# A change to a kernel

A Trainium2 kernel in Tile. Each change is traced through the code before it is run; then its result is given, and at the end why.

## The inputs

From the reference program:

~~~python
D_MODEL = 1024
BATCH = 1
SEQ = 512
DEPTH = 2
GRID_W = 64
CTX_LEN = 256
N_EVEN = (DEPTH + 1) // 2
N_ODD = DEPTH // 2
N_MOD = 6
D_FF = 4 * D_MODEL
HEAD_DIM = D_MODEL // 16
MLA_HEADS = 8
MLA_NOPE = HEAD_DIM
MLA_ROPE = HEAD_DIM // 2
MLA_V = HEAD_DIM
MLA_Q_LORA = 3 * D_MODEL // 8
MLA_KV_LORA = D_MODEL // 4
GQA_HEADS = 8
GQA_KV_HEADS = 2
GQA_DIM = HEAD_DIM
ATTN_PARTS = (MLA_Q_LORA, MLA_KV_LORA, MLA_ROPE,
              GQA_HEADS * GQA_DIM, GQA_KV_HEADS * GQA_DIM, GQA_KV_HEADS * GQA_DIM)
ATTN_IN = sum(ATTN_PARTS)
ATTN_SPLITS = tuple(sum(ATTN_PARTS[:i + 1]) for i in range(len(ATTN_PARTS) - 1))
MIX_WIDTH = MLA_HEADS * MLA_V + GQA_HEADS * GQA_DIM
ROPE_THETA = 10000.0
Q_BLOCK = 128
HYENA_ORDER = 2
HYENA_SHORT = 3
HYENA_BANDS = 8
HYENA_EMB = 1 + 2 * HYENA_BANDS
HYENA_FILTER_HIDDEN = 64
HYENA_FAST_DECAY = 0.3
HYENA_SLOW_DECAY = 1.5
HYENA_TARGET = 1e-2
EPS = 1e-6
kernel_name = "hybrid_mla_gqa_hyena_dit"
F32 = jnp.float32
~~~

The reference program's inputs, by name, type and shape:

~~~text
x: float32 [1, 512, 1024]
c: float32 [1, 1024]
ctx: float32 [1, 256, 1024]
c_ctx: float32 [1024]
w_mod: float32 [2, 1024, 6144]
b_mod: float32 [2, 6144]
norm1_g: float32 [2, 1024]
norm2_g: float32 [2, 1024]
mlp_w1: float32 [2, 1024, 4096]
mlp_w2: float32 [2, 4096, 1024]
a_w_in: float32 [1, 1024, 1440]
a_q_a_g: float32 [1, 384]
a_w_q_b: float32 [1, 384, 768]
a_kv_a_g: float32 [1, 256]
a_w_kv_b: float32 [1, 256, 1024]
a_q_norm_g: float32 [1, 64]
a_k_norm_g: float32 [1, 64]
a_w_out: float32 [1, 1024, 1024]
h_w_in: float32 [1, 1024, 3072]
h_conv_w: float32 [1, 3, 3072]
h_conv_b: float32 [1, 3072]
h_f_w1: float32 [1, 17, 64]
h_f_b1: float32 [1, 64]
h_f_w2: float32 [1, 64, 64]
h_f_b2: float32 [1, 64]
h_f_w3: float32 [1, 64, 64]
h_f_b3: float32 [1, 64]
h_f_freq: float32 [1, 3, 64]
h_f_w4: float32 [1, 64, 4096]
h_skip: float32 [1, 2, 1024]
h_w_out: float32 [1, 1024, 1024]
final_g: float32 [1024]
~~~

## The kernel

This version passes the check below. Parts that the changes do not touch are left out, as marked.

~~~python
import math
from contextlib import ExitStack
import numpy as np
import concourse.bass as bass
import concourse.tile as tile
from concourse import mybir
F32 = mybir.dt.float32
F32R = mybir.dt.float32r
AF = mybir.ActivationFunctionType
ALU = mybir.AluOpType
AX = mybir.AxisListType
P = 128
D, S, C, FF = 1024, 512, 256, 4096
L = S + C
KD = D // P
EPS = 1e-6
QL, KVL, RP, HD = 384, 256, 32, 64
NH = 8
SC_MLA = 1.0 / math.sqrt(96.0)
SC_GQA = 1.0 / math.sqrt(64.0)
MAGIC = 12582912.0
TWO_PI_HI = 6.28125
TWO_PI_LO = 2.0 * math.pi - TWO_PI_HI
HALVES = (slice(0, 256), slice(256, 512))
class Split:
    def __init__(self, hi, lo):
        self.hi, self.lo = hi, lo
    def __getitem__(self, key):
        return Split(self.hi[key], self.lo[key])
class Alias:
    def __init__(self, pool, names):
        self.pool, self.names = pool, names
    def tile(self, shape, dtype, name):
        slot, bufs = self.names[name]
        return self.pool.tile(shape, dtype, name=slot, bufs=bufs)
def f(ap):
    return ap.bitcast(F32)
class Kernel:
    def __init__(self, tc, a, out, dbg=None):
        self.tc, self.nc, self.a, self.out, self.dbg = tc, tc.nc, a, out, dbg or {}
        self.bg = []
    def dump(self, name, ap):
        if name in self.dbg:
            self.nc.sync.dma_start(out=self.dbg[name], in_=ap)
    def rows(self, ap):
        return ap[0].rearrange("(b p o) d -> o b p d", b=2, o=2)
    def tick(self, n=1):
        for _ in range(n):
            while self.bg:
                try:
                    next(self.bg[0])
                    break
                except StopIteration:
                    self.bg.pop(0)
    def zip_bg(self, *lists):
        qs = [list(q) for q in lists]
        while any(qs):
            for q in qs:
                while q:
                    try:
                        next(q[0])
                        break
                    except StopIteration:
                        q.pop(0)
            yield
    def drain(self):
        while self.bg:
            self.tick()
    def mm3(self, ps, w, x, first, last):
        mm = self.nc.tensor.matmul
        mm(ps, w.hi, x.hi, start=first, stop=False)
        mm(ps, w.hi, x.lo, start=False, stop=False)
        mm(ps, w.lo, x.hi, start=False, stop=last)
    def big(self):
        return self.psA.tile([P, 2, 512], F32, name="big")
    def cv(self):
        return self.psB.tile([P, 512], F32, name="cv", bufs=5)
    def sm(self):
        return self.psB.tile([P, 512], F32, name="sm")
    def split_w(self, r3, wp=None):
        nc = self.nc
        wp = wp or self.wp
        kt, n = r3.shape[1], r3.shape[2]
        hi = wp.tile([P, kt, n], F32R, name="whi")
        lo = wp.tile([P, kt, n], F32R, name="wlo")
        nc.scalar.copy(hi, r3)
        nc.vector.tensor_tensor(out=lo, in0=r3, in1=f(hi), op=ALU.subtract)
        return Split(hi, lo)
    def fetch(self, src, kt, n):
        raw = self.wp.tile([P, kt, n], F32, name="wraw")
        self.nc.sync.dma_start(out=raw, in_=src.rearrange("(k p) n -> p k n", p=P))
        return raw
    def weights(self, srcs, kt):
        raw = self.fetch(srcs[0], kt, srcs[0].shape[1])
        for i, src in enumerate(srcs):
            cur, n = raw, src.shape[1]
            if i + 1 < len(srcs):
                raw = self.fetch(srcs[i + 1], kt, srcs[i + 1].shape[1])
            yield [self.split_w(cur[:, :, m:min(m + P, n)]) for m in range(0, n, P)]
    def weight(self, src, kt, n, wps=(None, None)):
        raw = self.fetch(src, kt, n)
        return [self.split_w(raw[:, :, m:min(m + P, n)], wps[m // P]) for m in range(0, n, P)]
    def weight_heads(self, src, kt, heads, e0, en, per):
        raw = self.wp.tile([P, kt, heads, en], F32, name="wraw")
        v = src.rearrange("(k p) (h e) -> p k h e", p=P, e=per)
        for k in range(kt):
            self.nc.sync.dma_start(out=raw[:, k], in_=v[:, k, :, e0:e0 + en])
        return self.split_w(raw.rearrange("p k h e -> p k (h e)"))
    def split_to(self, dst, src, act=True, lo_eng=None):
        nc = self.nc
        if act:
            nc.scalar.copy(dst.hi, src)
        else:
            nc.vector.tensor_copy(dst.hi, src)
        (lo_eng or nc.vector).tensor_tensor(out=dst.lo, in0=src, in1=f(dst.hi), op=ALU.subtract)
    def newton(self, y, v, t, eng=None):
        V = self.nc.vector
        (eng or V).tensor_tensor(out=t, in0=y, in1=y, op=ALU.mult)
        V.scalar_tensor_tensor(out=t, in0=t, scalar=-0.5, in1=v, op0=ALU.mult, op1=ALU.mult)
        V.scalar_tensor_tensor(out=y, in0=t, scalar=1.5, in1=y, op0=ALU.add, op1=ALU.mult)
    def rsqrt_bcast(self, pool, ps, n, inv_n, tag, tmp=None):
        nc = self.nc
        y = pool.tile([P, n], F32, name=tag + "y")
        v = pool.tile([P, n], F32, name=tag + "v")
        t = pool.tile([P, n], F32, name=tmp or tag + "t")
        nc.scalar.activation(out=y, in_=ps, func=AF.Abs_reciprocal_sqrt, bias=self.epsc, scale=inv_n)
        nc.vector.tensor_scalar(out=v, in0=ps, scalar1=inv_n, scalar2=EPS, op0=ALU.mult, op1=ALU.add)
        self.newton(y, v, t)
        return y
    def constants(self):
        nc, a = self.nc, self.a
        cp = self.const
        cst = cp.tile([P, a["k_cst"].shape[1]], F32, name="cst")
# ... lines 134 to 138 left out
        self.ones = cp.tile([P, P], F32, name="ones")
        nc.vector.memset(self.ones, 1.0)
        self.epsc = cp.tile([P, 1], F32, name="epsc")
        nc.vector.memset(self.epsc, EPS)
        self.epsc2 = cp.tile([P, 1], F32, name="epsc2")
    def conditioning(self, tp):
        nc, a = self.nc, self.a
        rows = lambda ap: ap.rearrange("(n p) -> n p", p=P)
        r = tp.tile([16, P], F32, name="crow")
# ... lines 148 to 152 left out
        cc = self.const.tile([P, 16], F32, name="silu")
# ... lines 154 to 156 left out
    def vectors(self, tp):
# ... lines 158 to 160 left out
        A = tp.tile([P, P], F32, name="vA")
        B = tp.tile([P, P], F32, name="vB")
        Cv = tp.tile([32, P], F32, name="vC")
# ... lines 164 to 175 left out
        for i, nm in enumerate(("h_f_b1", "h_f_b2", "h_f_b3")):
# ... lines 177 to 182 left out
        self.Acol = cp.tile([P, P], F32, name="Acol")
        self.Bcol = cp.tile([P, P], F32, name="Bcol")
        self.Ccol = cp.tile([P, 8], F32, name="Ccol")
# ... lines 186 to 192 left out
        B_ = self.Bcol
# ... lines 194 to 201 left out
    def mod_start(self, tp):
        nc, a = self.nc, self.a
        ps = [self.sm() for _ in range(4)]
        self.xnT = tp.tile([P, KD, L], F32, name="xnT")
        xs = []
        for k in range(KD):
            w = tp.tile([P, 2048], F32, name="wm", bufs=3)
            nc.sync.dma_start(out=w, in_=a["w_mod"][0, k * P:(k + 1) * P, 0:2048])
            if 1 <= k < 7:
                xt = tp.tile([P, D], F32, name="n0x", bufs=3)
                t = k - 1
                src = self.rows(a["x"])[t // 2, t % 2] if t < 4 else a["ctx"][0, (t - 4) * P:(t - 3) * P]
                nc.sync.dma_start(out=xt, in_=src)
                xs.append(xt)
# ... lines 216 to 221 left out
    def norm0(self, tp, t, xt):
        nc = self.nc
        xn = tp.tile([P, D], F32, name="n0n", bufs=2)
        st = tp.tile([P, 4], F32, name="n0s", bufs=2)
# ... lines 226 to 231 left out
        for src, dst in ((xt, self.xT), (xn, self.xnT)):
# ... lines 233 to 238 left out
            if src is xt:
                nc.scalar.copy(o, ps)
            else:
                nc.vector.tensor_copy(o, ps)
    def mod_finish(self, tp):
        nc, ps, cp = self.nc, self.mod_ps, self.const
        rows = []
        for n in range(4):
            row = tp.tile([2, 512], F32, name=f"modrow{n}")
            if n % 2:
                nc.vector.tensor_copy(row, ps[n][0:2])
            else:
                nc.scalar.copy(row, ps[n][0:2])
            rows.append(row)
# ... lines 253 to 258 left out
        for v in range(2):
            t = cp.tile([P, 16], F32, name=f"shsc{v}")
# ... lines 261 to 263 left out
            self.shsc.append(t)
    def modulate0(self, h, v, cols):
        nc = self.nc
        for k in range(KD):
            sh, g = self.shsc[v][:, k:k + 1], self.shsc[v][:, 8 + k:9 + k]
            x = self.xnT[:, k, cols]
            nc.vector.tensor_scalar(out=x, in0=x, scalar1=g, scalar2=sh, op0=ALU.mult, op1=ALU.add)
            self.split_to(h[:, k], x)
    def mod_chunks(self, l, ms, res):
        nc, a = self.nc, self.a
        nm = len(ms)
        out = self.const.tile([P, nm, 8], F32, name=f"mod{l}_{ms[0]}")
        for i, m in enumerate(ms):
            res[m] = out[:, i]
        def gen():
            mb = self.mod_bufs
            R = self.modp.tile([P, 4, 32], F32, name="modR", bufs=1)
            for i, m in enumerate(ms):
                acc = self.modp.tile([P, 1024], F32, name="modacc", bufs=1)
                for k in range(KD):
                    w = self.modp.tile([P, 1024], F32, name="modw", bufs=mb)
                    nc.sync.dma_start(out=w, in_=a["w_mod"][l, k * P:(k + 1) * P, m * D:(m + 1) * D])
                    s = self.silu[:, k:k + 1]
                    if l == 0:
                        nc.scalar.activation(out=w if k else acc, in_=w, func=AF.Identity, scale=s)
                        if k:
                            nc.gpsimd.tensor_tensor(out=acc, in0=acc, in1=w, op=ALU.add)
                    elif k == 0:
                        nc.vector.tensor_scalar(out=acc, in0=w, scalar1=s, scalar2=None, op0=ALU.mult)
                    else:
                        nc.vector.scalar_tensor_tensor(out=acc, in0=w, scalar=s, in1=acc, op0=ALU.mult, op1=ALU.add)
                    yield
                tr = self.modp.tile([P, 1024], F32, name="modw", bufs=mb)
# ... lines 297 to 305 left out
            for i, m in enumerate(ms):
                nc.vector.tensor_tensor(out=out[:, i], in0=o[:, i], in1=self.bmod(l, m), op=ALU.add)
                if m in (1, 4):
                    self.fold_gain(out[:, i], self.n1g(l) if m == 1 else self.n2g(l))
            yield
        return gen()
    def fold_gain(self, sc, g):
        self.nc.vector.scalar_tensor_tensor(out=sc, in0=sc, scalar=1.0, in1=g, op0=ALU.add, op1=ALU.mult)
    def inv_rms(self, np_, cols):
        nc = self.nc
        n = cols.stop - cols.start
        ps = self.sm()[:, 0:n]
        acc = np_.tile([P, n], F32, name="nacc")
        for k in range(KD):
            s = acc if k == 0 else np_.tile([P, n], F32, name="nsq")
            nc.scalar.activation(out=s, in_=self.xT[:, k, cols], func=AF.Square)
            if 0 < k < KD - 1:
                nc.vector.tensor_tensor(out=acc, in0=acc, in1=s, op=ALU.add)
# ... lines 324 to 326 left out
    def normT(self, np_, h, gcol, shcol, cols):
        nc = self.nc
        R = self.inv_rms(np_, cols)
        n = cols.stop - cols.start
        for k in range(KD):
            t = np_.tile([P, n], F32, name="nxr")
            u = np_.tile([P, n], F32, name="nu")
            nc.vector.scalar_tensor_tensor(out=t, in0=self.xT[:, k, cols], scalar=gcol[:, k:k + 1], in1=R,
                                           op0=ALU.mult, op1=ALU.mult)
            nc.scalar.activation(out=h.hi[:, k, cols], in_=t, func=AF.Identity, bias=shcol[:, k:k + 1])
            if k % 2:
                nc.scalar.activation(out=u, in_=t, func=AF.Identity, bias=shcol[:, k:k + 1])
            else:
                nc.vector.tensor_scalar(out=u, in0=t, scalar1=shcol[:, k:k + 1], scalar2=None, op0=ALU.add)
            nc.vector.tensor_tensor(out=h.lo[:, k, cols], in0=u, in1=f(h.hi[:, k, cols]), op=ALU.subtract)
    def new_h(self, hp):
        return Split(hp.tile([P, KD, S], F32R, name="h_hi"), hp.tile([P, KD, S], F32R, name="h_lo"))
    def rope(self, pool, out, src, cos, sin, mask, tag):
        nc = self.nc
        sh = pool.tile(list(src.shape), F32, name=tag + "sh")
        b = pool.tile(list(src.shape), F32, name=tag + "b")
        nc.vector.stream_shuffle(sh, src, mask)
        nc.gpsimd.tensor_tensor(out=b, in0=src, in1=cos, op=ALU.mult)
        nc.vector.tensor_tensor(out=sh, in0=sh, in1=sin, op=ALU.mult)
        nc.gpsimd.tensor_tensor(out=out, in0=sh, in1=b, op=ALU.add)
    def row_scale(self, ip, tp, ps, n, scale):
        nc = self.nc
        row = tp.tile([8, S], F32, name="srow")[0:n]
# ... lines 355 to 358 left out
        y = ip.tile([P, 4 * n], F32, name=f"qry{n}")
        v, t_ = (tp.tile([P, 32], F32, name=nm)[:, 0:4 * n] for nm in ("qrv", "qrt"))
# ... lines 361 to 365 left out
    def attn_in(self, hl, hc, w0, gp, ip, tp):
        nc, a = self.nc, self.a
        w_in = a["a_w_in"][0]
        rt = tp.tile([P, 2, S], F32, name="ropet")
# ... lines 370 to 374 left out
        def block_done(fn=None):
            while later:
                later.pop(0)()
            if fn:
                later.append(fn)
            next(hidden, None)
            self.tick(3)
        def proj(ps, w, mn=P):
            for k in range(KD):
                self.mm3(ps[0:mn, 0, :], w[:, k], hl[:, k], k == 0, k == KD - 1)
            for k in range(KD):
                self.mm3(ps[0:mn, 1, 0:C], w[:, k], hc[:, k], k == 0, k == KD - 1)
# ... lines 387 to 390 left out
        for c in range(2):
            w = w0 if c == 0 else next(ws)
            if c == 0:
                p2 = [self.sm(), self.sm()]
# ... lines 395 to 397 left out
            for m in range(2):
                j = 2 * c + m
                ps = p2[m] if c == 0 else self.sm()
                for k in range(KD):
                    if c:
                        self.mm3(ps, w[m][:, k], hl[:, k], k == 0, k == KD - 1)
                s = tp.tile([P, S], F32, name="sqS")
                nc.scalar.activation(out=s, in_=ps, func=AF.Square)
                q0 = tp.tile([P, S], F32, name="gq0")
                nc.scalar.activation(out=q0, in_=ps, func=AF.Identity, scale=self.Ccol[:, 6:7])
                block_done(lambda j=j, s=s: nc.tensor.matmul(pss[0:8], self.ind[:, j, 0:8], s, start=(j == 0), stop=(j == 3)))
                q = gp.tile([P, S], F32, name=f"gq{j}")
# ... lines 410 to 416 left out
        gk = tp.tile([P, L], F32, name="prj", bufs=3)
# ... lines 418 to 420 left out
        gvT = tp.tile([P, L], F32, name="prj", bufs=3)
        nc.scalar.copy(gvT, flat(psv))
        sq = tp.tile([P, L], F32, name="sqL")
# ... lines 424 to 429 left out
        R = self.rsqrt_bcast(tp, flat(pr), L, 1.0 / HD, "r", "sqL")
# ... lines 431 to 435 left out
        for g in range(2):
            st = Split(gp.tile([P, L], F32R, name=f"gK{g}hi"), gp.tile([P, L], F32R, name=f"gK{g}lo"))
            o, x = slice(64 * g, 64 * g + 64), slice(64 - 64 * g, 128 - 64 * g)
            nc.scalar.copy(st.hi[o], gk[o])
            nc.vector.tensor_tensor(out=st.lo[o], in0=gk[o], in1=f(st.hi[o]), op=ALU.subtract)
# ... lines 441 to 443 left out
        self.gV = ip.tile([P, 6, 2, P], F32R, name="gV")
# ... lines 445 to 455 left out
        for m in range(2):
            ps = self.big()
            proj(ps, w[m])
            t = tp.tile([P, L], F32, name="prj", bufs=3)
            nc.scalar.copy(t, flat(ps))
            sq = tp.tile([P, L], F32, name="sqL")
            nc.scalar.activation(out=sq, in_=t, func=AF.Square)
            def stat(m=m, sq=sq):
                for b, n in ((0, S), (1, C)):
                    nc.tensor.matmul(prs[:, b, 0:n], self.ones, sq[:, b * S:b * S + n], start=(m == 0), stop=(m == 1))
# ... lines 466 to 471 left out
        R = self.rsqrt_bcast(tp, flat(prs), L, 1.0 / KVL, "r", "sqL")
        self.ckv = Split(ip.tile([P, 2, L], F32R, name="ckvhi"), ip.tile([P, 2, L], F32R, name="ckvlo"))
# ... lines 474 to 477 left out
        rt = tp.tile([P, 2, S], F32, name="ropet")
        nc.sync.dma_start(out=rt, in_=a["k_rope"][:, 2:4])
        kr = tp.tile([32, L], F32, name="prj", bufs=3)
        nc.scalar.copy(kr, flat(ps)[0:32])
        self.rope(tp, kr[:, 0:S], kr[:, 0:S], rt[0:32, 0], rt[0:32, 1], m8, "rp")
        self.kr = Split(ip.tile([32, L], F32R, name="krhi"), ip.tile([32, L], F32R, name="krlo"))
        self.split_to(self.kr, kr)
        psc = self.sm()
        self.cq = Split(ip.tile([P, 3, S], F32R, name="cqhi"), ip.tile([P, 3, S], F32R, name="cqlo"))
        for c, n in ((0, 256), (1, 128)):
            w = next(ws)
            for mm in range(n // P):
# ... lines 490 to 493 left out
                s = tp.tile([P, S], F32, name="sqS")
                nc.scalar.activation(out=s, in_=ps, func=AF.Square)
                block_done(lambda m=m, s=s: nc.tensor.matmul(psc[0:1], self.ind[:, 4 + m, 8:9], s, start=(m == 0), stop=(m == 2)))
                q0 = tp.tile([P, S], F32, name="gq0")
# ... lines 498 to 502 left out
    def score_tile(self, ap, score, scale_j, t):
# ... lines 504 to 507 left out
        sm = ap.tile([P, 4], F32, name="smx", bufs=12)
# ... lines 509 to 511 left out
        p = ap.tile([P, L], F32, name="prob", bufs=7)
# ... lines 513 to 516 left out
    def heads(self, ap, op, todo, last, bg=1):
        nc = self.nc
        def pair_steps(h, half, Ps, vsel):
# ... lines 520 to 523 left out
            def tr(i):
                pt = self.sm()
                for k2 in range(2):
                    for t in range(2):
                        nc.tensor.transpose(pt[:, 256 * k2 + t * P:256 * k2 + (t + 1) * P],
                                            Ps[t][:, (2 * i + k2) * P:(2 * i + k2 + 1) * P], self.ident)
                hi = ap.tile([P, S], F32R, name="pThi", bufs=3)
                lo = ap.tile([P, S], F32R, name="pTlo", bufs=3)
                self.split_to(Split(hi, lo), pt)
                pts.append((hi, lo))
            def pv(i):
                for k2 in range(2):
                    kt = 2 * i + k2
                    v = vsel(kt)
                    for x in pts[i]:
                        nc.tensor.matmul(po, v, x[:, 256 * k2:256 * k2 + 256],
                                         start=(kt == 0 and x is pts[i][0]), stop=(kt == 5 and x is pts[i][1]))
            for step in ("t0", "t1", "v0", None, "t2", "v1", "v2"):
                if step:
                    (tr if step[0] == "t" else pv)(int(step[1]))
                else:
                    yield
            if half == 1:
                r0 = 64 * (h % 2)
                if h % 2 == 0:
                    self.of = ap.tile([P, S], F32, name="ofull", bufs=2)
                of = self.of
                nc.scalar.copy(of[r0:r0 + 64], self.po[64:128])
                nc.vector.tensor_tensor(out=of[r0:r0 + 64], in0=self.po[0:64], in1=of[r0:r0 + 64], op=ALU.add)
                if h % 2 == 1:
                    O = Split(op.tile([P, S], F32R, name="Ohi"), op.tile([P, S], F32R, name="Olo"))
                    self.split_to(O, of, lo_eng=nc.gpsimd)
                    self.O[h // 2] = O
        def advance(g):
            if g is not None:
                next(g, None)
        for h, prepare in todo:
            score, sj, vsel = prepare()
            for half in range(2):
                back = self.pairs.pop(0) if len(self.pairs) >= 2 else None
                Ps = [self.score_tile(ap, score, sj, 2 * half)]
                advance(back)
# ... lines 566 to 574 left out
    def gqa(self, ap):
        nc = self.nc
        def prepare(h):
            j, h2, g = h // 2, h % 2, h // 4
            qs = ap.tile([P, S], F32R, name="qst", bufs=2)
            o, x = slice(64 * h2, 64 * h2 + 64), slice(64 - 64 * h2, 128 - 64 * h2)
            nc.scalar.copy(qs[o], self.gq[j][o])
            nc.vector.tensor_tensor(out=qs[x], in0=self.gq[j][o], in1=f(qs[o]), op=ALU.subtract)
            def score(s, t):
                q = qs[:, t * P:(t + 1) * P]
                for b, n in ((0, S), (1, C)):
                    sl = slice(b * S, b * S + n)
                    nc.tensor.matmul(s[:, b, 0:n], q, self.gK[g].hi[:, sl], start=True, stop=False)
                    nc.tensor.matmul(s[:, b, 0:n], q, self.gK[g].lo[:, sl], start=False, stop=True)
            return score, h, lambda kt: self.gV[:, kt, g]
        return [(8 + h, lambda h=h: prepare(h)) for h in range(NH)]
    def mla_values(self, mp, gp):
# ... lines 592 to 594 left out
        V = mp.tile([P, 6, NH, P], F32R, name="mV")
        self.mV, self.qr = V, []
        for t in range(6):
            ps = self.sm()
            tok = slice(t * P, (t + 1) * P)
            pso = ps.rearrange("p (h e) -> p h e", h=NH)
            n = 0
# ... lines 602 to 608 left out
        mrope = self.wp.tile([P, 4, S], F32, name="wraw")
        nc.sync.dma_start(out=mrope[:, 0:2], in_=a["k_rope"][:, 2:4])
        wr = self.weight_heads(w_q, 3, NH, 64, 32, 96)
        for g in range(2):
# ... lines 613 to 618 left out
            s = Split(mp.tile([P, S], F32R, name=f"qr{g}hi"), mp.tile([P, S], F32R, name=f"qr{g}lo"))
# ... lines 620 to 622 left out
    def mla(self, ap):
# ... lines 624 to 627 left out
        def prepare(h):
            j = h // 2
            if h % 2 == 0:
# ... lines 631 to 640 left out
                for h2 in range(2):
                    hh = h + h2
                    r = slice(64 * h2, 64 * h2 + 64)
                    K = Split(ap.tile([96, L], F32R, name="mKhi", bufs=2), ap.tile([96, L], F32R, name="mKlo", bufs=2))
                    Q = Split(ap.tile([96, S], F32R, name="mQhi", bufs=2), ap.tile([96, S], F32R, name="mQlo", bufs=2))
                    self.split_to(K[0:64], pkf[r])
                    self.split_to(Q[0:64], psq[r])
                    hr = slice(32 * (hh % 4), 32 * (hh % 4) + 32)
                    for dst, src in ((K.hi[64:96], self.kr.hi), (K.lo[64:96], self.kr.lo),
                                     (Q.hi[64:96], qr[hh // 4].hi[hr]), (Q.lo[64:96], qr[hh // 4].lo[hr])):
                        nc.sync.dma_start(out=f(dst), in_=f(src))
                    self.mkq[hh] = K, Q
            K, Q = self.mkq[h]
            def score(s, t):
                q = Q[:, t * P:(t + 1) * P]
                for b, n in ((0, S), (1, C)):
                    self.mm3(s[:, b, 0:n], q, K[:, b * S:b * S + n], True, True)
            return score, 8, lambda kt: V[:, kt, h]
        return [(h, lambda h=h: prepare(h)) for h in range(NH)]
    def add_proj(self, *args, **kw):
        for _ in self.add_proj_steps(*args, **kw):
            self.tick()
    def add_proj_steps(self, w_src, rows, gcol, rhs, cols=slice(0, S), kept=None):
        nc = self.nc
        kt = len(rows)
        n = cols.stop - cols.start
        for c in range(4):
            src = w_src[rows[0] * P:(rows[0] + kt) * P, 256 * c:256 * c + 256]
            w = kept[2 * c:2 * c + 2] if kept else [None, None]
            if not isinstance(w[0], Split):
                w = self.weight(src, kt, 256, w)
                if kept and kept[2 * c]:
                    kept[2 * c:2 * c + 2] = w
            for m in range(2):
                d = 2 * c + m
                ps = self.sm()[:, 0:n]
                for k in range(kt):
                    self.mm3(ps, w[m][:, k], rhs(k)[:, cols], k == 0, k == kt - 1)
                xt = self.xT[:, d, cols]
                nc.vector.scalar_tensor_tensor(out=xt, in0=ps, scalar=gcol[:, d:d + 1], in1=xt,
                                               op0=ALU.mult, op1=ALU.add)
                yield
    def project_norm_project(self, proj, norm, h, weights):
        A, B = HALVES
# ... lines 685 to 697 left out
    def mlp_up(self, l, h, mp, g, first=()):
        nc, a = self.nc, self.a
        H = []
        def act(ps):
            r = mp.tile([P, S], F32, name="mr", bufs=2)
            nc.scalar.activation(out=r, in_=ps, func=AF.Relu)
            s = mp.tile([P, S], F32, name="ms", bufs=2)
            nc.vector.scalar_tensor_tensor(out=s, in0=ps, scalar=0.0, in1=r, op0=ALU.max, op1=ALU.mult)
            hh = Split(mp.tile([P, S], F32R, name="mHhi", bufs=9), mp.tile([P, S], F32R, name="mHlo", bufs=9))
            self.split_to(hh, s)
            H.append(hh)
            self.tick()
# ... lines 710 to 719 left out
        return H
    def mlp_down(self, l, H, gcol, g, cols=slice(0, S), kept=None):
        self.add_proj(self.a["mlp_w2"][l], list(range(8 * g, 8 * g + 8)), gcol, lambda k: H[k], cols, kept)
    def sine(self, fp, ps, bcol, fcol):
        V = self.nc.vector
        y = fp.tile([P, L], F32, name="prj", bufs=3)[0:64, 0:S]
        t = fp.tile([P, L], F32, name="prj", bufs=3)[0:64, 0:S]
        V.tensor_scalar(out=y, in0=ps, scalar1=bcol, scalar2=fcol, op0=ALU.add, op1=ALU.mult)
        V.tensor_scalar(out=t, in0=y, scalar1=1.0 / (2.0 * math.pi), scalar2=MAGIC, op0=ALU.mult, op1=ALU.add)
        V.tensor_scalar(out=t, in0=t, scalar1=MAGIC, scalar2=None, op0=ALU.subtract)
        V.scalar_tensor_tensor(out=y, in0=t, scalar=-TWO_PI_HI, in1=y, op0=ALU.mult, op1=ALU.add)
        V.scalar_tensor_tensor(out=y, in0=t, scalar=-TWO_PI_LO, in1=y, op0=ALU.mult, op1=ALU.add)
        V.tensor_scalar(out=y, in0=y, scalar1=3.1415925, scalar2=-3.1415925, op0=ALU.min, op1=ALU.max)
        self.nc.scalar.activation(out=y, in_=y, func=AF.Sin)
        return y
    def load_tables(self, pool, names):
        nc, a = self.nc, self.a
        order = {"CET": 0, "SET": 1, "CO": 2, "SO": 3, "CE": 4, "SE": 5}
        res = {}
        for n in names:
            i = order[n]
            hi = pool.tile([P, 2, 256], F32R, name=n + "hi", bufs=1)
            lo = pool.tile([P, 2, 256], F32R, name=n + "lo", bufs=1)
            nc.gpsimd.dma_start(out=hi, in_=a["k_dft"][:, i, 0])
            nc.gpsimd.dma_start(out=lo, in_=a["k_dft"][:, i, 1])
            res[n] = Split(hi, lo)
        return res
    def filter_mlp(self, fp, cp):
        nc, a = self.nc, self.a
        ft = fp.tile([P, L], F32, name="prj", bufs=3)[0:17, 0:S]
        ws = fp.tile([P, L], F32, name="sqL")
# ... lines 751 to 762 left out
        self.h3 = cp.tile([P, S], F32R, name="h3st", bufs=1)
# ... lines 764 to 766 left out
    def filter_unit(self, fp, T, n, c, kdst):
        nc, a = self.nc, self.a
        ch = slice(256 * c, 256 * c + 256)
        wf = fp.tile([64, 2, 256], F32, name="w4raw", bufs=1)
        for dr in range(2):
            nc.sync.dma_start(out=wf[:, dr], in_=a["h_f_w4"][0][:, (dr * 2 + n) * D + 256 * c:(dr * 2 + n) * D + 256 * c + 256])
        win = fp.tile([P, 4, 256], F32, name="win", bufs=1)
        nc.sync.dma_start(out=win, in_=a["k_win"][:, :, ch])
        skip = fp.tile([P, 256], F32, name="skip")
        nc.scalar.dma_start(out=skip, in_=a["h_skip"][0, n:n + 1, ch].broadcast_to([P, 256]))
        eo, spl = [], []
        for i, op in enumerate((ALU.add, ALU.subtract)):
            ws = fp.tile([64, 256], F32, name="w4s")
            nc.vector.tensor_tensor(out=ws, in0=wf[:, 0], in1=wf[:, 1], op=op)
            w2 = Split(fp.tile([P, 256], F32R, name="w4hi"), fp.tile([P, 256], F32R, name="w4lo"))
# ... lines 782 to 785 left out
            e = fp.tile([P, 4, 256], F32, name=f"eo{i}", bufs=1)
            for t2 in range(2):
                ps = self.sm()
                for tt in range(2):
                    t = 2 * t2 + tt
                    par, blk = t // 2, t % 2
                    lhs = self.h3[:, 256 * blk + par:256 * blk + 256:2]
                    o = ps[:, 256 * tt:256 * tt + 256]
                    nc.tensor.matmul(o, lhs, w2.hi, start=True, stop=False)
                    nc.tensor.matmul(o, lhs, w2.lo, start=False, stop=True)
                nc.vector.tensor_tensor(out=e[:, 2 * t2:2 * t2 + 2], in0=ps.rearrange("p (t n) -> p t n", t=2),
                                        in1=win[:, 2 * t2:2 * t2 + 2], op=ALU.mult)
            eo.append(e)
            yield
        pn = self.sm()
        sq = fp.tile([P, 4, 256], F32, name="eohi", bufs=2)
        sq2 = fp.tile([P, 4, 256], F32, name="eolo", bufs=2)
# ... lines 803 to 808 left out
        v = fp.tile([P, 256], F32, name="fv")
        y = fp.tile([P, 256], F32, name="fy")
        t_ = fp.tile([P, 256], F32, name="ft")
# ... lines 812 to 818 left out
        for i in range(2):
            s = Split(fp.tile([P, 4, 256], F32R, name="eohi", bufs=2), fp.tile([P, 4, 256], F32R, name="eolo", bufs=2))
# ... lines 821 to 827 left out
        for i, (te, to) in enumerate((("CET", "CO"), ("SET", "SO"))):
            pe, po = self.sm(), self.sm()
            if i:
                yield
            for ps, tab, off in ((pe, T[te], 0), (po, T[to], 2)):
                for ft in range(2):
                    for tt in range(2):
                        self.mm3(ps[:, 256 * ft:256 * ft + 256], tab[:, tt, ft * P:(ft + 1) * P],
                                 spl[i][:, off + tt], tt == 0, tt == 1)
            ka = fp.tile([P, 2, 256], F32, name="ka")
            kb = fp.tile([P, 2, 256], F32, name="kb")
            v3 = lambda ap: ap.rearrange("p (t n) -> p t n", t=2)
            nc.vector.tensor_tensor(out=ka, in0=v3(pe), in1=yb, op=ALU.mult)
            nc.vector.tensor_tensor(out=kb, in0=v3(po), in1=yb, op=ALU.mult)
            if i == 0:
                nc.gpsimd.tensor_tensor(out=ka, in0=ka, in1=sb, op=ALU.add)
            K = fp.tile([P, 2, 512], F32, name="Kout")
            nc.gpsimd.tensor_tensor(out=v3(K[:, 0]), in0=ka, in1=kb, op=ALU.add)
            if i == 0:
                nc.gpsimd.tensor_tensor(out=v3(K[:, 1]), in0=ka, in1=kb, op=ALU.subtract)
            else:
                nc.gpsimd.tensor_tensor(out=v3(K[:, 1]), in0=kb, in1=ka, op=ALU.subtract)
            nc.sync.dma_start(out=kdst[:, 2 * i:2 * i + 2], in_=K)
    def hyena_conv(self, hp, T, u, K):
        nc = self.nc
        ps = {}
        for nm, off in (("CO", 2), ("CET", 0), ("SO", 2), ("SET", 0)):
            p = self.cv()
            for ft in range(2):
                for tt in range(2):
                    self.mm3(p[:, 256 * ft:256 * ft + 256], T[nm][:, tt, ft * P:(ft + 1) * P],
                             u[:, off + tt], tt == 0, tt == 1)
            ps[nm] = p
        tl = lambda n, b=1: hp.tile([P, 512], F32, name=n, bufs=b)
        V, G, A = nc.vector, nc.gpsimd, nc.scalar
        tt = lambda e, o, x, y, op: e.tensor_tensor(out=o, in0=x, in1=y, op=op)
        cb, sb = tl("fcb"), tl("fsb")
        A.copy(cb, ps["CO"])
        A.copy(sb, ps["SO"])
        Ur1, Ur2, Us1, Us2 = tl("Ur1"), tl("Ur2"), tl("Us1"), tl("Us2")
        tt(V, Ur1, ps["CET"], cb, ALU.add)
        tt(V, Ur2, ps["CET"], cb, ALU.subtract)
        tt(V, Us1, ps["SET"], sb, ALU.add)
        tt(V, Us2, sb, ps["SET"], ALU.subtract)
        Y = []
        for Ur, Us, kr, ks in ((Ur1, Us1, 0, 2), (Ur2, Us2, 1, 3)):
            Yr, t2 = tl("Yr%d" % kr), tl("ftmp", 2)
            tt(V, Yr, Ur, K[:, kr], ALU.mult)
            tt(G, t2, Us, K[:, ks], ALU.mult)
            tt(G, Ur, Ur, K[:, ks], ALU.mult)
            tt(V, Us, Us, K[:, kr], ALU.mult)
            tt(V, Yr, Yr, t2, ALU.subtract)
            tt(V, Ur, Ur, Us, ALU.add)
            Y.append((Yr, Ur))
        (Yr1, Ys1), (Yr2, Ys2) = Y
        res = {}
        for nm, x, y, op in (("CE", Yr1, Yr2, ALU.add), ("SE", Ys1, Ys2, ALU.subtract),
                             ("CO", Yr1, Yr2, ALU.subtract), ("SO", Ys1, Ys2, ALU.add)):
            t = tl("fcmb", 2)
            tt(G if nm in ("CO", "SO") else V, t, x, y, op)
            s = Split(hp.tile([P, 512], F32R, name="P%shi" % nm, bufs=1), hp.tile([P, 512], F32R, name="P%slo" % nm, bufs=1))
            self.split_to(s, t)
            res[nm] = s
        return res
    def hyena(self, h, zp, first, open_hp, kdram, gcol, finish):
        nc, a = self.nc, self.a
        w_in, w_out = a["h_w_in"][0], a["h_w_out"][0]
        Z, Y = {}, {}
        def shorts(c, nm, base, m, ps):
            ct = (base + 256 * c) // P + m
            t = zp.tile([P, S], F32, name="z" + nm, bufs=4 if nm == "x2" else 2)
            nc.scalar.activation(out=t, in_=ps, func=AF.Identity, bias=self.cb(ct), scale=self.cw(1, ct))
            for o0, i0, n, tap in ((1, 256, 255, 0), (0, 256, 256, 2), (256, 0, 256, 0), (256, 1, 255, 2)):
                nc.vector.scalar_tensor_tensor(out=t[:, o0:o0 + n], in0=ps[:, i0:i0 + n], scalar=self.cw(tap, ct),
                                               in1=t[:, o0:o0 + n], op0=ALU.mult, op1=ALU.add)
            Z[c][nm].append(t)
        def project(c, parts=(("v", 2048), ("x1", 0), ("x2", 1024))):
            z = Z.setdefault(c, {})
            for nm, base in parts:
                col = base + 256 * c
                w = self.weight(w_in[:, col:col + 256], KD, 256)
                z[nm] = []
                for m in range(2):
                    ps = self.sm()
                    for k in range(KD):
                        self.mm3(ps, w[m][:, k], h[:, k], k == 0, k == KD - 1)
                    shorts(c, nm, base, m, ps)
                    yield
        def chunk(c):
            z = Z[c]
            u = Split(hp.tile([P, 4, 256], F32R, name="uhi", bufs=1), hp.tile([P, 4, 256], F32R, name="ulo", bufs=1))
            x1 = hp.tile([P, 4, 256], F32, name="x1T", bufs=1)
            for nm in ("v", "x1"):
                for o in range(2):
                    ps = self.cv()
                    for tt in range(2):
                        for m in range(2):
                            nc.tensor.transpose(ps[:, 256 * tt + m * P:256 * tt + (m + 1) * P],
                                                z[nm][m][:, 256 * o + 128 * tt:256 * o + 128 * tt + 128], self.ident)
                    pv = ps.rearrange("p (t n) -> p t n", t=2)
                    if nm == "v":
                        self.split_to(u[:, 2 * o:2 * o + 2], pv)
                    else:
                        nc.scalar.copy(x1[:, 2 * o:2 * o + 2], pv)
            K = hp.tile([P, 4, 512], F32, name="Kin", bufs=1)
            nc.sync.dma_start(out=K, in_=kdram[0][c])
            yield 1
            Pm = self.hyena_conv(hp, T, u, K)
            yield 2
            u = Split(hp.tile([P, 4, 256], F32R, name="uhi", bufs=1), hp.tile([P, 4, 256], F32R, name="ulo", bufs=1))
            for o, tabs in ((0, ("CE", "SE")), (1, ("CO", "SO"))):
                ps = self.cv()
                for tt in range(2):
                    n = 0
                    for nm in tabs:
                        for ft in range(2):
                            self.mm3(ps[:, 256 * tt:256 * tt + 256], T[nm][:, ft, tt * P:(tt + 1) * P],
                                     Pm[nm][:, 256 * ft:256 * ft + 256], n == 0, n == 3)
                            n += 1
                t = hp.tile([P, 2, 256], F32, name="y1", bufs=2)
                nc.vector.tensor_tensor(out=t, in0=ps.rearrange("p (t n) -> p t n", t=2),
                                        in1=x1[:, 2 * o:2 * o + 2], op=ALU.mult)
                self.split_to(u[:, 2 * o:2 * o + 2], t)
            K = hp.tile([P, 4, 512], F32, name="Kin", bufs=1)
            nc.sync.dma_start(out=K, in_=kdram[1][c])
            yield 3
            Pm = self.hyena_conv(hp, T, u, K)
            yield 4
            for m in range(2):
                ps = self.cv()
                for o, tabs in ((0, ("CE", "SE")), (1, ("CO", "SO"))):
                    n = 0
                    for nm in tabs:
                        for ft in range(2):
                            self.mm3(ps[:, 256 * o:256 * o + 256], Pm[nm][:, 256 * ft + m * P:256 * ft + (m + 1) * P],
                                     T[nm][:, ft, :], n == 0, n == 3)
                            n += 1
                t = hp.tile([P, 2, 256], F32, name="y1", bufs=2)
                nc.vector.tensor_tensor(out=t, in0=ps.rearrange("p (o m) -> p o m", o=2), in1=z["x2"][m].rearrange("p (o m) -> p o m", o=2), op=ALU.mult)
                s = Split(hp.tile([P, S], F32R, name="yhi", bufs=4), hp.tile([P, S], F32R, name="ylo", bufs=4))
                self.split_to(s, t.rearrange("p o m -> p (o m)"))
                Y[2 * c + m] = s
        wo = lambda c, cols=slice(0, S), kept=None: self.add_proj_steps(
            w_out, list(range(2 * c - 2, 2 * c + 2)), gcol, lambda k: Y[2 * c - 2 + k], cols, kept)
        Z[0] = {"v": []}
        for m in range(2):
            shorts(0, "v", 2048, m, first[m])
        hp = open_hp()
        T = self.load_tables(hp, ("CET", "SET", "CO", "SO", "CE", "SE"))
        for _ in project(0, (("x1", 0), ("x2", 1024))):
            pass
        for c in range(4):
            other = project(c + 1) if c < 3 else wo(1)
            for n in chunk(c):
                for _ in range((0, 1, 2, 1, 2)[n] if c < 3 else (0, 0, 3, 1, 4)[n]):
                    next(other, None)
            for _ in other:
                pass
        kept = [Alias(p, {"whi": (hi, b), "wlo": (lo, b)}) for p, hi, lo, b in (
            (zp, "zv", "zx1", 2), (zp, "zv", "zx1", 2), (hp, "fcb", "fsb", 1), (hp, "Yr0", "Yr1", 1),
            *((hp, f"P{nm}hi", f"P{nm}lo", 1) for nm in ("CE", "SE", "CO", "SO")))]
        def last(hf):
            for _ in wo(3, hf, kept):
                pass
        return finish(last)
    def final(self, fp, hf):
        nc = self.nc
        o = hf // 256
        R = self.inv_rms(fp, slice(hf, hf + 256))
        xn = fp.tile([P, KD, 256], F32, name="fxn", bufs=1)
        for k in range(KD):
            nc.vector.scalar_tensor_tensor(out=xn[:, k], in0=self.xT[:, k, hf:hf + 256], scalar=self.fing(k), in1=R,
                                           op0=ALU.mult, op1=ALU.mult)
        for b in range(2):
            res = fp.tile([P, D], F32, name="fo")
            for h in range(2):
                ps = self.sm()
                for k4 in range(4):
                    nc.tensor.transpose(ps[:, k4 * P:(k4 + 1) * P], xn[:, 4 * h + k4, b * P:(b + 1) * P], self.ident)
                if h:
                    nc.scalar.copy(res[:, 512:1024], ps)
                else:
                    nc.vector.tensor_copy(res[:, 0:512], ps)
            nc.sync.dma_start(out=self.rows(self.out)[o, b], in_=res)
    def build(self, stage=99):
        tc, nc, a = self.tc, self.nc, self.a
        pool = tc.tile_pool
        with ExitStack() as es:
            E = es.enter_context
            self.const = E(pool(name="const", bufs=1))
            dram = E(pool(name="dram", bufs=1, space=bass.MemoryType.DRAM))
            self.wp = E(pool(name="wp", bufs=2))
            kd = [[dram.tile([P, 4, 512], F32, name=f"kd{n}_{c}") for c in range(4)] for n in range(2)]
            self.xT = E(pool(name="pers", bufs=1, side="right")).tile([P, KD, S], F32, name="xT")
            self.constants()
            self.O = {}
            ps_es = E(ExitStack())
            psum = lambda **kw: ps_es.enter_context(pool(space=bass.MemoryType.PSUM, **kw))
            self.psA = psum(name="psA", bufs=2)
            self.psB = psum(name="psB", bufs=4)
            with pool(name="hp0", bufs=1) as hp0:
                m0 = {}
                self.mod_bufs = 3
                mod_es = E(ExitStack())
                self.modp = mod_es.enter_context(pool(name="modp", bufs=1))
                self.bg = [self.mod_chunks(0, (2, 3, 4, 5), m0)]
                with pool(name="setup", bufs=1, side="right") as tp:
# ... lines 1035 to 1039 left out
                    hl, hc = (Split(hp0.tile([P, KD, n], F32R, name=nm + "_hi"), hp0.tile([P, KD, n], F32R, name=nm + "_lo"))
                              for nm, n in (("hl", S), ("hc", C)))
                    self.modulate0(hl, 0, slice(0, S))
                    self.modulate0(hc, 1, slice(S, L))
                if stage == 1:
                    self.dump("hl", f(hl.hi))
# ... lines 1046 to 1058 left out
            with pool(name="mp", bufs=1) as mp, pool(name="ap", bufs=1) as ap:
                wo = a["a_w_out"][0]
                with pool(name="gx", bufs=1) as gx:
                    self.bg = [self.mla_values(mp, gx)]
# ... lines 1063 to 1066 left out
                with pool(name="kq", bufs=1) as kq:
                    todo = self.mla(kq)
                    self.heads(ap, op, todo[:1], False)
                    self.heads(ap, op, [], False)
                    self.bg = [self.add_proj_steps(wo, (4, 5, 6, 7), m0[2], lambda k: self.O[4 + k])]
                    self.heads(ap, op, todo[1:], True, 2)
                    self.drain()
            ip_es.close()
            hp_es = E(ExitStack())
            hp = hp_es.enter_context(pool(name="hp", bufs=1, side="right"))
            np_es = E(ExitStack())
            wx = np_es.enter_context(pool(name="wx", bufs=2, side="right"))
            np_ = np_es.enter_context(pool(name="np", bufs=2, side="right"))
            kept = [np_es.enter_context(pool(name="kept", bufs=8, side="right"))] * 8
            nc.scalar.activation(out=self.epsc2, in_=self.epsc, func=AF.Abs_reciprocal_sqrt)
            ps_es.close()
            self.psB = psum(name="psC", bufs=8)
            h = self.new_h(hp)
            first = self.project_norm_project(
                lambda hf: self.add_proj(wo, (0, 1, 2, 3), m0[2], lambda k: self.O[k], hf, kept),
                lambda hf: self.normT(np_, h, m0[4], m0[3], hf), h,
                lambda: self.weight(a["mlp_w1"][0][:, 0:256], KD, 256, (wx, wx)))
            op_es.close()
# ... lines 1090 to 1094 left out
            with pool(name="mlp", bufs=1) as mp:
                with ExitStack() as bg_es:
                    for g in range(4):
                        H = self.mlp_up(0, h, mp, g, () if g else first)
                        if g == 0:
# ... lines 1100 to 1102 left out
                            T = self.load_tables(fp, ("CET", "SET", "CO", "SO"))
# ... lines 1104 to 1111 left out
                wx = np_es.enter_context(pool(name="wx2", bufs=2, side="right"))
                h = self.new_h(hp)
                with pool(name="np2", bufs=2) as np_, pool(name="kept", bufs=4) as kp:
                    kept = [kp] * 4 + [None] * 4
                    first = self.project_norm_project(
                        lambda hf: self.mlp_down(0, H, m0[5], 3, hf, kept),
                        lambda hf: self.normT(np_, h, m1[1], m1[0], hf), h,
                        lambda: self.weight(a["h_w_in"][0][:, 2048:2304], KD, 256, (wx, wx)))
            self.dump("xT", self.xT)
            if stage == 3:
                return
            hy_es = E(ExitStack())
            zp = hy_es.enter_context(pool(name="zp", bufs=1))
            hy = []
            def open_hy():
                np_es.close()
                ps_es.close()
                self.psB = psum(name="psD", bufs=3)
                hy.append(hy_es.enter_context(pool(name="hy", bufs=1)))
                return hy[0]
            def finish(proj):
                ps_es.close()
                self.psB = psum(name="psE", bufs=8)
                h = self.new_h(hp)
                np_ = Alias(hy[0], {"nacc": ("Ur1", 1), "nsq": ("ftmp", 2), "ny": ("Us1", 1), "nv": ("Us2", 1),
                                    "nt": ("Ur2", 1), "nxr": ("fcmb", 2), "nu": ("y1", 2)})
                wx = (Alias(hy[0], {"whi": ("uhi", 1), "wlo": ("ulo", 1)}),
                      Alias(hy[0], {"whi": ("x1T", 1), "wlo": ("Kin", 1)}))
                return h, self.project_norm_project(
                    proj, lambda hf: self.normT(np_, h, m1[4], m1[3], hf), h,
                    lambda: self.weight(a["mlp_w1"][1][:, 0:256], KD, 256, wx))
            h, first = self.hyena(h, zp, first, open_hy, kd, m1[2], finish)
            self.dump("xT", self.xT)
            if stage == 4:
                return
            hy_es.close()
            with pool(name="mlp", bufs=1, side="right") as mp:
                H = self.mlp_up(1, h, mp, 0, first)
                for g in range(3):
                    self.mlp_down(1, H, m1[5], g)
                    H = self.mlp_up(1, h, mp, g + 1)
                with pool(name="fin", bufs=2) as fp, pool(name="kept", bufs=6) as kp:
                    kept = [kp] * 6 + [None] * 2
                    for hf in HALVES:
                        self.mlp_down(1, H, m1[5], 3, hf, kept)
                        self.final(fp, hf.start)
def _r12(x):
    u = np.ascontiguousarray(x, np.float32).view(np.uint32).astype(np.uint64)
    u = (u + 0x7FF + ((u >> 12) & 1)) >> 12 << 12
    return u.astype(np.uint32).view(np.float32)
def _tables():
# ... lines 1163 to 1179 left out
    for i, w in enumerate((HD, RP)):
        nf = w // 4
        inv = (np.float32(10000.0) ** (-np.arange(nf, dtype=np.float32) / np.float32(nf))).astype(np.float32)
        for p in range(P):
            e = p % w
            pos = row if e < w // 2 else col
            ang = pos.astype(np.float32) * inv[e % nf]
            rope[p, 2 * i] = np.cos(ang.astype(np.float64))
            rope[p, 2 * i + 1] = np.sin(ang.astype(np.float64)) * (-1.0 if e % (w // 2) < nf else 1.0)
    t["k_rope"] = rope
    th = 2.0 * np.pi * (np.arange(256)[:, None] + 0.5) / 1024.0
# ... lines 1191 to 1209 left out
_INS = ["x", "c", "ctx", "c_ctx", "w_mod", "b_mod", "norm1_g", "norm2_g", "mlp_w1", "mlp_w2", "a_w_in",
# ... lines 1211 to 1213 left out
def kernel(**inputs):
    import concourse.bacc as _bacc
    from concourse.bass_utils import run_bass_kernel_spmd as _run
    nc = _bacc.Bacc("TRN2", target_bir_lowering=False, num_devices=1)
    arrays, aps = {}, {}
    data = {n: np.ascontiguousarray(inputs[n]) for n in _INS}
    data.update(_tables())
    for name, arr in data.items():
        arrays[f"in_{name}"] = arr
        aps[name] = nc.dram_tensor(f"in_{name}", arr.shape, mybir.dt.from_np(arr.dtype), kind="ExternalInput").ap()
    out = nc.dram_tensor("out_0", (1, S, D), F32, kind="ExternalOutput").ap()
# ... lines 1225 to 1229 left out
~~~

## The check

Each version is built for the chip and then run in the instruction-level simulator with its race detector on. The run must end, and the outputs must be finite and agree with the reference within bounds. A version can fail by a data race, a semaphore race, a deadlock, NaN or inf, wrong values, a read of memory that it has not written, or a refusal by the build. The simulator fills memory that was never written with NaN and refuses most reads of bytes that still belong to an earlier tile. Tile gives a tile its slot at its first write; tiles of one tag take their slots in the order in which the code first writes them, while other ready work may be reordered; a deadlock over slots is found when the kernel is built.

## Change 1, to the kernel above

~~~diff
--- before.py
+++ after.py
@@ -1,4 +1,5 @@
 import math
+from itertools import chain
 from contextlib import ExitStack
 import numpy as np
 import concourse.bass as bass
@@ -871,7 +872,7 @@
         tt(V, Us2, sb, ps["SET"], ALU.subtract)
         Y = []
         for Ur, Us, kr, ks in ((Ur1, Us1, 0, 2), (Ur2, Us2, 1, 3)):
-            Yr, t2 = tl("Yr%d" % kr), tl("ftmp", 2)
+            Yr, t2 = tl("fsb" if kr else "fcb"), tl("ftmp", 2)
             tt(V, Yr, Ur, K[:, kr], ALU.mult)
             tt(G, t2, Us, K[:, ks], ALU.mult)
             tt(G, Ur, Ur, K[:, ks], ALU.mult)
@@ -895,13 +896,13 @@
         Z, Y = {}, {}
         def shorts(c, nm, base, m, ps):
             ct = (base + 256 * c) // P + m
-            t = zp.tile([P, S], F32, name="z" + nm, bufs=4 if nm == "x2" else 2)
+            t = zp.tile([P, S], F32, name="z" + nm, bufs=2)
             nc.scalar.activation(out=t, in_=ps, func=AF.Identity, bias=self.cb(ct), scale=self.cw(1, ct))
             for o0, i0, n, tap in ((1, 256, 255, 0), (0, 256, 256, 2), (256, 0, 256, 0), (256, 1, 255, 2)):
                 nc.vector.scalar_tensor_tensor(out=t[:, o0:o0 + n], in0=ps[:, i0:i0 + n], scalar=self.cw(tap, ct),
                                                in1=t[:, o0:o0 + n], op0=ALU.mult, op1=ALU.add)
             Z[c][nm].append(t)
-        def project(c, parts=(("v", 2048), ("x1", 0), ("x2", 1024))):
+        def project(c, parts):
             z = Z.setdefault(c, {})
             for nm, base in parts:
                 col = base + 256 * c
@@ -964,30 +965,31 @@
                             n += 1
                 t = hp.tile([P, 2, 256], F32, name="y1", bufs=2)
                 nc.vector.tensor_tensor(out=t, in0=ps.rearrange("p (o m) -> p o m", o=2), in1=z["x2"][m].rearrange("p (o m) -> p o m", o=2), op=ALU.mult)
-                s = Split(hp.tile([P, S], F32R, name="yhi", bufs=4), hp.tile([P, S], F32R, name="ylo", bufs=4))
+                s = Split(hp.tile([P, S], F32R, name="yhi", bufs=6), hp.tile([P, S], F32R, name="ylo", bufs=6))
                 self.split_to(s, t.rearrange("p o m -> p (o m)"))
                 Y[2 * c + m] = s
-        wo = lambda c, cols=slice(0, S), kept=None: self.add_proj_steps(
-            w_out, list(range(2 * c - 2, 2 * c + 2)), gcol, lambda k: Y[2 * c - 2 + k], cols, kept)
+        wo = lambda r0, r1, cols=slice(0, S), kept=None: self.add_proj_steps(
+            w_out, list(range(r0, r1)), gcol, lambda k: Y[r0 + k], cols, kept)
         Z[0] = {"v": []}
         for m in range(2):
             shorts(0, "v", 2048, m, first[m])
         hp = open_hp()
         T = self.load_tables(hp, ("CET", "SET", "CO", "SO", "CE", "SE"))
-        for _ in project(0, (("x1", 0), ("x2", 1024))):
+        for _ in project(0, (("x1", 0),)):
             pass
         for c in range(4):
-            other = project(c + 1) if c < 3 else wo(1)
+            other = chain(project(c, (("x2", 1024),)),
+                          project(c + 1, (("v", 2048), ("x1", 0))) if c < 3 else wo(0, 6))
             for n in chunk(c):
-                for _ in range((0, 1, 2, 1, 2)[n] if c < 3 else (0, 0, 3, 1, 4)[n]):
+                for _ in range((0, 1, 2, 1, 2)[n] if c < 3 else (0, 1, 3, 2, 4)[n]):
                     next(other, None)
             for _ in other:
                 pass
         kept = [Alias(p, {"whi": (hi, b), "wlo": (lo, b)}) for p, hi, lo, b in (
-            (zp, "zv", "zx1", 2), (zp, "zv", "zx1", 2), (hp, "fcb", "fsb", 1), (hp, "Yr0", "Yr1", 1),
+            (zp, "zv", "zx1", 2), (zp, "zv", "zx1", 2), (hp, "fcb", "fsb", 1), (zp, "zx2", "zx2", 2),
             *((hp, f"P{nm}hi", f"P{nm}lo", 1) for nm in ("CE", "SE", "CO", "SO")))]
         def last(hf):
-            for _ in wo(3, hf, kept):
+            for _ in wo(6, 8, hf, kept):
                 pass
         return finish(last)
     def final(self, fp, hf):
~~~

### Trace

**1. The hunks.**
- a. Imports `chain`.
- b. `hyena_conv`: `Yr` moves from tags `Yr0`/`Yr1` to `fcb`/`fsb` (pool `hy`, bufs 1).
- c. `shorts`: tag `zx2` (pool `zp`) goes from 4 slots to 2.
- d. `project` loses its default `parts`.
- e. `yhi`/`ylo` go from 4 slots to 6.
- f. `wo` takes a row range, so `kt` is 6 or 2 instead of 4. This touches `wraw`, `whi`, `wlo` in `wp` (bufs 2) and `sm` tiles in `psD` (bufs 3).
- g. The x2 projection of chunk c is now interleaved into chunk c, with new step counts for c = 3.
- h. `kept[3]` becomes `(zp, "zx2", "zx2", 2)`, and the last projection covers rows 6..7.

**2. `Yr` on `fcb`/`fsb`.** Can `Yr` get its slot?
- `cb` is read only by `Ur1` and `Ur2`, and `sb` only by `Us1` and `Us2`. All four instructions precede `tt(V, Yr, Ur, K[:, kr], ALU.mult)`.
- For kr = 0, `Yr1` takes `fcb` once `Ur2` is done. For kr = 1, `Yr2` takes `fsb` once `Us2` is done. Neither reader depends on `Yr`.
- The first access of each `Yr` is a full 512-column write.
- The last readers of `Yr1` and `Yr2` are the `CE` and `CO` combines. The next call's `A.copy(cb, ps["CO"])` waits for those. They need `fcmb` slots, which are freed by `split_to`, and `split_to` needs `P..hi/lo` slots, which are freed by matmuls of the previous inverse stage, all earlier in program order.

Shape and dtype equal those of `cb`, and no cycle forms.

**3. The interleave for c < 3.** `other` yields in the order x2m0(c), x2m1(c), v m0, v m1, x1 m0, x1 m1 of c+1. The counts for n = 1..4 are 1, 2, 1, 2, total 6, matching the six yields.
- After yield 1: x2m0.
- After yield 2: x2m1 and v m0.
- After yield 3: v m1.
- After yield 4: x1 m0 and x1 m1.

Is `z["x2"][m]` present when read? The read follows `yield 4`, and both x2 tiles are appended by the steps after yield 2. `chunk` holds `z = Z[c]` and `project` uses `Z.setdefault(c, {})`, the same dict. For c = 0, `Z[0]` gets `v` from `shorts` and `x1` from `project(0, (("x1", 0),))` before `chunk(0)`. The `v` and `x1` of c+1 are both complete before `chunk(c+1)` transposes them.

**4. Slots in `zp`.**
- `zx2`, 2 slots: the two tiles of chunk c are last read in the tail of `chunk(c)`. Those of c+1 are first written after yield 1 of `chunk(c+1)`, later than that tail, so at most 2 are live.
- `zv` and `zx1`: the tiles of chunk c are read by the transposes before `yield 1`, and those of c+1 are written after yield 2 or later.

Every reuse follows the last read of the earlier tile.

**5. Weight slots in `wp`.** `weight` fetches one `wraw` and makes two `whi`/`wlo` pairs, filling both slots.
- The x2 weights are split at the first step, and m1's matmuls come at the second step.
- The v weights are split at the third step, after x2m1's matmuls in program order. The x1 weights follow v m1 in the same way.

`chain` runs the generators strictly in sequence, so no third pair is wanted while two have later readers.

**6. c = 3.** `other` holds 2 x2 yields and the 8 yields of `wo(0, 6)`, 10 in all. The counts 1+3+2+4 also total 10.
- After yield 1: x2m0.
- After yield 2: x2m1, d0, d1.
- After yield 3: d2, d3.
- After yield 4: d4..d7.

`rows = 0..5` and `kt = 6`, so `src = w_src[0:768, ...]`. `wraw` is [128, 6, 256], smaller than the KD = 8 tiles already under that tag. `rhs(k) = Y[0..5]` were all written in chunks 0 to 2. Each group is `mm3(..., k == 0, k == kt - 1)` on a fresh `sm` bank of 512 columns, so `start` opens each group alone.

**7. `yhi`/`ylo` with 6 slots.** Is this a deadlock?
- `Y[0..5]` fill all 6 slots.
- `Y[6]` and `Y[7]` are written in the tail of `chunk(3)` and need slots freed by `Y[0]` and `Y[1]`, whose last readers are the d7 matmuls.
- d7 is the tenth `next`, made after yield 4 and before the generator resumes into the tail. Its matmuls therefore precede `split_to(s, ...)` in program order.
- d7 needs `Y[0..5]`, a `wp` slot and an `sm` slot. `sm` slots are freed by the VectorE add into `xT` or by `shorts`. None of these depend on the tail, which uses `cv` and `y1`.

The count of exactly 10 is what closes this.

**8. Coverage of the projection.** The old code used rows 0..3 and 4..7; the new code uses 0..5 and 6..7. In `wo(6, 8)`, `src` is rows 768:1024 and `rhs(k) = Y[6 + k]`. Each part adds `ps * gcol` into `xT`, so all eight rows contribute once and only rounding differs. The early add into `xT` does not touch `h`, which x2(3) reads.

**9. `kept[3]` on `zx2` twice.** For c = 1, m = 1, `split_w` allocates `hi` and `lo` under the same tag with bufs 2.
- Two tiles take two slots, each [128, 2, 128] F32R = 1 KiB against a 2 KiB slot.
- The previous occupants, x2(3) m0 and m1, are last read in the tail of `chunk(3)`, before `finish(last)`.
- `hi` is written first by `nc.scalar.copy(hi, r3)`, then `lo`, which reads `hi`. Both stay live through both halves, and nothing printed allocates `zx2` again.
- `kept[2]` takes `fcb`/`fsb` after the last `Yr` readers. The `np_` and `wx` aliases in `finish` name none of `Yr0`, `Yr1`, `fcb`, `fsb` or `zx2`.
- `bufs=2` agrees with the value in `shorts`.

`project_norm_project` is partly left out; the call signature `last(hf)` is unchanged.

**10. Space per partition.** `zx2` saves 2 × 2048 = 4096 B and `Yr0`/`Yr1` save 4096 B. `yhi`/`ylo` add 4 × 2048 = 8192 B. Pool `zp` shrinks by 4096 B and `hy` grows by 4096 B, so the sum is unchanged. PSUM remains `cv` 5 banks plus `sm` 3 banks.

**11. Engines and operands.** The `Yr` instructions keep their engines, with SBUF operands starting at partition 0. The moved `shorts` reads `ps` first from ScalarE, then from VectorE, ordered through `t`.

**12. Weighing.** No fault was found in the printed lines. The riskiest new access is the write of `Y[6]` into a `yhi` slot held by `Y[0]`. The tuple `(0, 1, 3, 2, 4)` closes it by issuing all ten steps before the tail. Next in risk is the pair of `zx2` tiles in two slots, closed by `bufs=2` and the earlier last read. Residual risk lies in the scheduler's slot handling with zero spare slots. The forecast is that the version passes.

Verdict before the run: it passes the check (chance of passing: 88 in 100).

### Result

The version passed the check.

## Why change 1 passed

A near version deadlocked:

~~~text
DeadlockException: Deadlock detected!
Tile yhi_10504 (needed by I-10506, InstTensorCopy from kernel.py::113) is waiting for a slot of tag 'yhi' (without tag= or offset=, a tile's tag is its name) of pool 'hy' (bufs=4); all of that tag's slots are held by yhi_9346, yhi_9377, yhi_9925, yhi_9956.
Tile whi_10860 (needed by I-10862, InstTensorCopy from kernel.py::87) is waiting for a slot of tag 'whi' (without tag= or offset=, a tile's tag is its name) of pool 'wp' (bufs=2); all of that tag's slots are held by whi_10748, whi_10752.
[cut]
~~~

From that version to this one:

~~~diff
--- before.py
+++ after.py
@@ -873,5 +873,5 @@
         Y = []
         for Ur, Us, kr, ks in ((Ur1, Us1, 0, 2), (Ur2, Us2, 1, 3)):
-            Yr, t2 = tl("Yr%d" % kr), tl("ftmp", 2)
+            Yr, t2 = tl("fsb" if kr else "fcb"), tl("ftmp", 2)
             tt(V, Yr, Ur, K[:, kr], ALU.mult)
             tt(G, t2, Us, K[:, ks], ALU.mult)
@@ -966,5 +966,5 @@
                 t = hp.tile([P, 2, 256], F32, name="y1", bufs=2)
                 nc.vector.tensor_tensor(out=t, in0=ps.rearrange("p (o m) -> p o m", o=2), in1=z["x2"][m].rearrange("p (o m) -> p o m", o=2), op=ALU.mult)
-                s = Split(hp.tile([P, S], F32R, name="yhi", bufs=4), hp.tile([P, S], F32R, name="ylo", bufs=4))
+                s = Split(hp.tile([P, S], F32R, name="yhi", bufs=6), hp.tile([P, S], F32R, name="ylo", bufs=6))
                 self.split_to(s, t.rearrange("p o m -> p (o m)"))
                 Y[2 * c + m] = s
@@ -987,5 +987,5 @@
                 pass
         kept = [Alias(p, {"whi": (hi, b), "wlo": (lo, b)}) for p, hi, lo, b in (
-            (zp, "zv", "zx1", 2), (zp, "zv", "zx1", 2), (hp, "fcb", "fsb", 1), (hp, "Yr0", "Yr1", 1),
+            (zp, "zv", "zx1", 2), (zp, "zv", "zx1", 2), (hp, "fcb", "fsb", 1), (zp, "zx2", "zx2", 2),
             *((hp, f"P{nm}hi", f"P{nm}lo", 1) for nm in ("CE", "SE", "CO", "SO")))]
         def last(hf):
~~~

The tightest place is the lifetime of the `Y` tiles. With `wo(0, 6)` running only inside `chunk(3)`, nothing reads `Y[0]` until chunk 3. `Y[0..5]`, two tiles from each of chunks 0 to 2, must therefore all be live at once. The line `name="yhi", bufs=6` (and `ylo`) gives exactly those six slots. `Y[6]` needs a freed slot, and the counts `(0, 1, 3, 2, 4)` issue all 2 + 8 = 10 steps of `other` before the tail of `chunk(3)` writes it.

The near version had the same schedule with `bufs=4`. Its message shows `yhi_10504` waiting on tag `yhi` in pool `hy`, with four holders. Tiles of one tag are first written in code order and nothing reads a `Y` tile before `wo(0, 6)`, so the holders are `Y[0..3]` and the waiter is `Y[4]`. A slot is released only after all readers of its tile. Each group of `wo(0, 6)` reads `rhs(k)` for k = 0..5, so a block's weight slots are freed only after `Y[4]` is written, while the slot of `Y[0]` is freed only after the last block. The second line fits this: `whi_10860` waits on two held `wp` slots, whose holders are likely the first block of `wo(0, 6)`.

The rule comes from the message and the code. The build found the cycle, so nothing reached a chip. In the original kernel, `bufs=4` held because `wo(1)` read only `Y[0..3]`: `Y[4]` and `Y[5]` waited for slots that `wo(1)` freed later in program order, and nothing in `wo(1)` waited on them.

The trace in hindsight. Step 7 decided it: six live `Y` tiles in six slots, with `Y[6]` written after the d7 matmuls. Steps 6 and 7 recount correctly (1+3+2+4 = 10), as does step 10 (4096 + 4096 saved, 8192 added). One overstatement in step 7, "The count of exactly 10 is what closes this", is not run; no run with a smaller count is shown. Step 12 repeats the overstatement when it says that the tuple closes the risk: the original kernel passed with the write of `Y[4]` ahead of the last read of `Y[0]` in program order, so that order is sufficient but not always needed. The trace put the risk on `Y[6]` and did not state that six is the minimum, which follows from each group reading `Y[0..5]`; the near version shows only that four is too few, and no run with five is shown. Step 9 rested on the left-out `project_norm_project`. The pass settles the doubt of step 12 about zero spare slots, for the build and the simulator only.

To carry over. When a change regroups or delays the consumer of loop-produced tiles, count how many tiles of that tag the consumer needs written before the first one can have its last read, and compare that count with `bufs`. Then check that the next write under the tag comes after that last read in program order, or that the last read does not depend on that write.
